# A change to a kernel

A Trainium2 kernel in Tile. Each change is traced through the code before it is run; then its result is given, and at the end why.

## The inputs

From the reference program:

~~~python
D_MODEL = 1024
BATCH = 1
SEQ = 1024
DEPTH = 2
GRID_W = 64
CTX_LEN = 256
MIX_WIDTH = D_MODEL
F_GROUPS = 4
F_CH = MIX_WIDTH // 2 // F_GROUPS
F_WIDTH = F_GROUPS * F_CH
H_DIFF = 4
DH = MIX_WIDTH // 2 // H_DIFF // 2
DV = 2 * DH
QK_WIDTH = H_DIFF * 2 * DH
ATT_WIDTH = H_DIFF * DV
F0 = 0
Q0 = F0 + F_WIDTH
K0 = Q0 + QK_WIDTH
V0 = K0 + QK_WIDTH
G0 = V0 + ATT_WIDTH
EVEN_IN = G0 + MIX_WIDTH
CONV_WIDTH = MIX_WIDTH
CONV_K = 3
ODD_IN = 4 * CONV_WIDTH
N_EVEN = (DEPTH + 1) // 2
N_ODD = DEPTH // 2
ROPE_BASE = 10000.0
Q_BLOCK = 128
EPS = 1e-6
ATTN_SCALE = DH ** -0.5
kernel_name = "hybrid_fourier_diffattn_shortconv_dit"
_drawn_inputs = setup_inputs
def setup_inputs(seed: int = 0) -> dict:
    key = jax.random.key(seed)
    ks = jax.random.split(key, 20)
    f32 = jnp.float32
    D = D_MODEL
    nrm = lambda k, shape, s: (jax.random.normal(k, shape, f32) * s)
    return {
        "x": nrm(ks[0], (BATCH, SEQ, D), 1.0),
        "c": nrm(ks[1], (BATCH, D), 1.0),
        "ctx": nrm(ks[2], (BATCH, CTX_LEN, D), 1.0),
        "c_ctx": nrm(ks[3], (D,), 1.0),
        "norm_g": 1.0 + nrm(ks[4], (DEPTH, D), 0.02),
        "ada_w": nrm(ks[5], (DEPTH, D, 3 * D), D ** -0.5),
        "ada_b": nrm(ks[6], (DEPTH, 3 * D), 0.01),
        "even_w_in": nrm(ks[7], (N_EVEN, D, EVEN_IN), D ** -0.5),
        "even_q_norm": 1.0 + nrm(ks[8], (N_EVEN, DH), 0.02),
        "even_k_norm": 1.0 + nrm(ks[9], (N_EVEN, DH), 0.02),
        "even_lambda_q1": nrm(ks[10], (N_EVEN, DH), 0.1),
        "even_lambda_k1": nrm(ks[11], (N_EVEN, DH), 0.1),
        "even_lambda_q2": nrm(ks[12], (N_EVEN, DH), 0.1),
        "even_lambda_k2": nrm(ks[13], (N_EVEN, DH), 0.1),
        "even_subln": 1.0 + nrm(ks[14], (N_EVEN, DV), 0.02),
        "even_w_out": nrm(ks[15], (N_EVEN, MIX_WIDTH, D), MIX_WIDTH ** -0.5),
        "odd_w_in": nrm(ks[16], (N_ODD, D, ODD_IN), D ** -0.5),
        "odd_conv_w": nrm(ks[17], (N_ODD, CONV_K, CONV_WIDTH), CONV_K ** -0.5),
        "odd_w_out": nrm(ks[18], (N_ODD, CONV_WIDTH, D), CONV_WIDTH ** -0.5),
    }
def setup_inputs(seed=0):
    import zlib
    import numpy as np
    out = dict(_drawn_inputs(seed))
    spreads = {}
    factors = {'even_q_norm': 8.0,
     'even_k_norm': 8.0,
     'even_lambda_q1': 8.0,
     'even_lambda_q2': 3.592,
     'even_subln': 7.583}
    for name, (base, spread) in spreads.items():
        noise = np.random.default_rng([zlib.crc32(name.encode()), seed]).standard_normal(out[name].shape)
        drawn = base * np.exp(spread * noise) if base else spread * noise
        out[name] = __import__('jax').numpy.asarray(drawn.astype(out[name].dtype))
    for name, factor in factors.items():
        out[name] = (out[name] * factor).astype(out[name].dtype)
    return out
~~~

## The kernel

This version passes the check below. Parts that the changes do not touch are left out, as marked.

~~~python
from contextlib import ExitStack
import numpy as np
import concourse.bass as bass
import concourse.tile as tile
from concourse import mybir
F32 = mybir.dt.float32
F32R = mybir.dt.float32r
AF = mybir.ActivationFunctionType
ALU = mybir.AluOpType
AX = mybir.AxisListType
PSUM = bass.MemoryType.PSUM
P = 128
D = 1024
T = 1024
TC = 256
KT = 8
NTC = TC // P
NK = NTC + T // P
NKEY = NK * P
NH = 4
EPS = 1e-6
LAM0 = 0.2
NB = 512
S_C, S_G, S_B, S_CW, S_SUB, S_QG, S_KG, S_L = 0, 16, 32, 80, 104, 105, 169, 233
S_N = 489
def block_kernel(tc, A):
# ... lines 27 to 29 left out
    def opn(name, side="left", space=None):
        kw = dict(name=name, bufs=1, side=side, reuse_waits="tile")
        if space is not None:
            kw["space"] = space
        cm = tc.tile_pool(**kw)
        pools[name] = (cm, cm.__enter__())
        return pools[name][1]
    def cls(*names):
        for n in names:
            pools.pop(n)[0].__exit__(None, None, None)
    f32 = lambda t: t.bitcast(F32)
    const = opn("const")
    wp = opn("w")
    hp = opn("h")
    pst = opn("pst", space=PSUM)
# ... lines 45 to 51 stand in the diff
    nc.sync.dma_start(out=cst, in_=A["cst"])
    sel, ident = cst[:, 0:2], cst[:, 2:2 + P]
    ones = const.tile([P, P], F32, name="ones")
    nc.vector.memset(ones, 1.0)
    mhalf = const.tile([P, 8], F32, name="mhalf")
    nc.vector.memset(mhalf, -0.5)
    ones_dv = const.tile([P, 1], F32, name="ones_dv")
    nc.vector.memset(ones_dv, 1.0 / P)
    xs = [[None] * KT for _ in range(2)]
    def load_x(half):
        for k in range(KT):
            t = hp.tile([P, NB], F32, name="xt", tag="h", bufs=33)
            nc.sync.dma_start(out=t, in_=A["xT"][k, :, half * NB:(half + 1) * NB])
            xs[half][k] = t
    cs = const.tile([P, KT, 32], F32, name="cs")
    nc.vector.memset(cs, 0.0)
    nc.scalar.activation(
        out=cs[:, :, 0:2], in_=small[:, S_C:S_C + 16].rearrange("p (k r) -> p k r", r=2), func=AF.Silu)
    shiftc = [const.tile([P, KT, 2], F32, name=f"shift{L}") for L in range(2)]
    sc = [const.tile([P, KT, 2], F32, name=f"sc{L}") for L in range(2)]
    gate = [const.tile([P, KT], F32, name=f"gate{L}") for L in range(2)]
    bias1 = const.tile([P, 2, KT], F32, name="bias1")
    nc.vector.tensor_scalar(
        out=bias1, in0=small[:, S_B:S_B + 48].rearrange("p (l k) -> p l k", l=2)[:, :, 8:16],
        scalar1=1.0, scalar2=None, op0=ALU.add)
    def ada_load(L, j):
        ts = []
        for q in range(2):
            t = adap.tile([P, 4, NB], F32, name="ada_raw", bufs=3)
            nc.sync.dma_start(out=t, in_=A["ada"][L, j, q])
            ts.append(t)
        return ts
    def ada_block(L, j, ts=None):
        ts = ts or ada_load(L, j)
        ps = pst.tile([P, NB], F32, name="ps_ada", tag="t", bufs=2)
        for kk in range(2):
            for i in range(4):
                k = 2 * i + kk
                nc.tensor.matmul(ps[32 * i:32 * i + 32, :], lhsT=cs[:, k, :], rhs=ts[k // 4][:, k % 4, :],
                                 start=kk == 0, stop=kk == 1)
        ev = adap.tile([P, NB], F32, name="ada_ev", bufs=1)
        nc.scalar.copy(out=ev, in_=ps)
        ps2 = pst.tile([P, 8], F32, name="ps_col", tag="t", bufs=2)
        for b in range(4):
            nc.tensor.matmul(ps2[:, 2 * b:2 * b + 2], lhsT=ev[:, b * P:(b + 1) * P], rhs=sel, start=True, stop=True)
        p3 = ps2.rearrange("p (b r) -> p b r", r=2)
        bb = S_B + 24 * L
        if j < 4:
            ks = slice(2 * j, 2 * j + 2)
            nc.vector.tensor_tensor(
                out=shiftc[L][:, ks, :], in0=p3[:, 0:2, :],
                in1=small[:, bb + 2 * j:bb + 2 * j + 2].unsqueeze(2).broadcast_to([P, 2, 2]), op=ALU.add)
            nc.vector.tensor_tensor(
                out=sc[L][:, ks, :], in0=p3[:, 2:4, :],
                in1=bias1[:, L, ks].unsqueeze(2).broadcast_to([P, 2, 2]), op=ALU.add)
            nc.vector.tensor_tensor(
                out=sc[L][:, ks, :], in0=sc[L][:, ks, :],
                in1=small[:, S_G + 8 * L + 2 * j:S_G + 8 * L + 2 * j + 2].unsqueeze(2).broadcast_to([P, 2, 2]),
                op=ALU.mult)
        else:
            ks = slice(4 * (j - 4), 4 * (j - 4) + 4)
# ... lines 113 to 124 stand in the diff
        nt = n // P
        ps = pst.tile([P, 8], F32, name="ps_ss", tag="t", bufs=2)
        for t in range(nt):
            nc.tensor.matmul(ps[:, t:t + 1], lhsT=acc_sq[:, t * P:(t + 1) * P], rhs=ones[:, 0:1],
                             start=True, stop=True)
        rs = pool.tile([P, 8], F32, name="rs", bufs=2)
        nc.vector.tensor_scalar(out=rs[:, :nt], in0=ps[:, :nt], scalar1=1.0 / width, scalar2=EPS,
                                op0=ALU.mult, op1=ALU.add)
        nc.gpsimd.tensor_tensor(out=rs[:, :nt], in0=rs[:, :nt], in1=mhalf[:, :nt], op=ALU.pow)
        dg = pool.tile([P, NB], F32, name="dg", bufs=1)
        for t in range(nt):
            nc.vector.tensor_scalar(out=dg[:, t * P:(t + 1) * P], in0=ident, scalar1=rs[:, t:t + 1], scalar2=None,
                                    op0=ALU.mult)
        psr = pst.tile([P, NB], F32, name="ps_r", tag="t", bufs=2)
        nc.tensor.matmul(psr[:, :n], lhsT=ones, rhs=dg[:, :n], start=True, stop=True)
        r = pool.tile([P, NB], F32, name=name, bufs=2)
        nc.scalar.copy(out=r[:, :n], in_=psr[:, :n])
        return r
    def sumsq(pool, tiles, n):
        a = pool.tile([P, NB], F32, name="ssq", bufs=2)
        for k, t in enumerate(tiles):
            if k == 0:
                nc.scalar.activation(out=a[:, :n], in_=t, func=AF.Square)
            else:
                s = pool.tile([P, NB], F32, name="sq", bufs=2)
# ... lines 150 to 156 stand in the diff
        nc.scalar.copy(out=hi, in_=x)
# ... lines 158 to 211 stand in the diff
                            op0=ALU.mult)
    nc.vector.tensor_copy(out=gains[:, 1, :], in_=small[:, S_KG:S_KG + 64])
    gt = {}
    for w in range(2):
        t1 = post.tile([P, KT, 64], F32, name=f"gt1_{w}")
        nc.gpsimd.tensor_tensor(out=t1, in0=rope[:, 0], in1=gains[:, w:w + 1, :].broadcast_to([P, KT, 64]),
                                op=ALU.mult)
        t2 = post.tile([P, KT, 64], F32, name=f"gt2_{w}")
        o4 = t2.rearrange("p t (c s j) -> p t c s j", c=2, s=2)
        i4 = rope[:, 1].rearrange("p t (c s j) -> p t c s j", c=2, s=2)
        g4 = gains[:, w, :].rearrange("p (c s j) -> p c s j", c=2, s=2)
        for s in range(2):
            for c in range(2):
# ... lines 225 to 247 stand in the diff
        nc.scalar.activation(out=sq, in_=ps, func=AF.Square)
        s8 = post.tile([P, 8], F32, name="s8", bufs=2)
        nc.vector.tensor_reduce(out=s8, in_=sq.rearrange("p (a d) -> p a d", d=64), op=ALU.add, axis=AX.X)
        nc.gpsimd.tensor_scalar(out=s8, in0=s8, scalar1=1.0 / 64, scalar2=EPS, op0=ALU.mult, op1=ALU.add)
        nc.gpsimd.tensor_tensor(out=s8, in0=s8, in1=mhalf, op=ALU.pow)
        kn = post.tile([P, NB], F32, name="kn", bufs=2)
# ... lines 254 to 266 stand in the diff
            for s in range(2):
# ... lines 268 to 285 stand in the diff
    wchunk(2)
    for tt in range(NTC, NK):
        qk_finish(proj_tok(tt, 2), 0, tt)
    for j in (4, 5):
        ada_block(0, j)
    for j in range(6):
        ada_block(1, j)
    sgd = tc.dram_tile((KT, P, T), F32, name="sgd")
    def proj_feat(w, rhs, half):
        ps = acc.tile([P, NB], F32, name="ps_feat", tag="acc", bufs=6)
        whi, wlo = w
        for k in range(KT):
            a, b = whi[:, k * P:(k + 1) * P], wlo[:, k * P:(k + 1) * P]
            nc.tensor.matmul(ps, lhsT=a, rhs=rhs[half][k][0], start=k == 0, stop=False)
            nc.tensor.matmul(ps, lhsT=a, rhs=rhs[half][k][1], start=False, stop=False)
            nc.tensor.matmul(ps, lhsT=b, rhs=rhs[half][k][0], start=False, stop=k == KT - 1)
        return ps
    for f in range(KT):
# ... lines 304 to 313 stand in the diff
    for i in range(4):
        nc.gpsimd.dma_start(out=tabs[:, i], in_=A["dft"][i])
    ftx = ftab.tile([P, NB + 2], F32R, name="ftx")
    nc.gpsimd.dma_start(out=ftx, in_=A["dftx"])
    zodd, alt = ftx[:, 0:NB], ftx[:, NB:NB + 2]
    cht = ftab.tile([P, 4, P], F32R, name="cht")
    nc.gpsimd.dma_start(out=cht, in_=A["dftc"])
    EO = [ftab.tile([P, 4, NB], F32R, name=f"eo{i}") for i in range(4)]
    wchunk(3)
    for n in range(4):
        psa = proj_tok(NTC + n, 3)
        a = fev.tile([P, NB], F32, name="fa", bufs=2)
        nc.scalar.copy(out=a, in_=psa)
        psb = proj_tok(NTC + n + 4, 3)
        for i, op in enumerate((ALU.add, ALU.subtract)):
            e = fev.tile([P, NB], F32, name=f"fe{i}", bufs=1)
            nc.vector.tensor_tensor(out=e, in0=a, in1=psb, op=op)
# ... lines 331 to 339 stand in the diff
        lo = pool.tile([P, n], F32R, name=name + "l", bufs=bufs)
        nc.vector.tensor_sub(out=lo, in0=src, in1=f32(hi))
        return hi, lo
    for g in range(4):
        cs_ = slice(g * P, (g + 1) * P)
        sg = fev.tile([P, T], F32, name="sgf", bufs=2)
        nc.sync.dma_start(out=sg, in_=sgd[g])
        pc = acc.tile([P, NB], F32, name="ps_gc", tag="acc", bufs=6)
        ps = acc.tile([P, NB], F32, name="ps_gs", tag="acc", bufs=6)
        p5 = pst.tile([P, 8], F32, name="ps_g5", tag="t", bufs=2)
        for i, (pp, th, tl) in enumerate(((pc, 0, 1), (ps, 2, 3))):
            for n in range(4):
                xh, xl = EO[2 * i][:, n, cs_], EO[2 * i + 1][:, n, cs_]
                nc.tensor.matmul(pp, lhsT=xh, rhs=tabs[:, th, n], start=n == 0, stop=False)
                nc.tensor.matmul(pp, lhsT=xh, rhs=tabs[:, tl, n], start=False, stop=False)
                nc.tensor.matmul(pp, lhsT=xl, rhs=tabs[:, th, n], start=False, stop=i == 1 and n == 3)
# ... lines 356 to 361 left out
        ch, cl = split(fev, pc, NB, "gc", 2)
        sh, sl = split(fev, ps, NB, "gs", 2)
        dh, dl = split(fev, p5[:, 0:2], 2, "g5", 2)
        pe = acc.tile([P, NB], F32, name="ps_fe", tag="acc", bufs=6)
        po = acc.tile([P, NB], F32, name="ps_fo", tag="acc", bufs=6)
        p6 = pst.tile([P, 8], F32, name="ps_f5", tag="t", bufs=2)
        for pp, a, b, i, n in ((pe, ch, cl, 0, NB), (po, sh, sl, 2, NB), (p6, dh, dl, 0, 2)):
            nc.tensor.matmul(pp[:, :n], lhsT=cht[:, i], rhs=a, start=True, stop=False)
            nc.tensor.matmul(pp[:, :n], lhsT=cht[:, i + 1], rhs=a, start=False, stop=False)
            nc.tensor.matmul(pp[:, :n], lhsT=cht[:, i], rhs=b, start=False, stop=True)
        e = fev.tile([P, NB], F32, name="fee", bufs=2)
        nc.scalar.copy(out=e, in_=pe)
        nc.vector.tensor_sub(out=fo[g][:, 0:NB], in0=e, in1=po)
        nc.vector.tensor_add(out=fo[g][:, NB:T], in0=e, in1=po)
        nc.vector.tensor_copy(out=fo[g][:, NB:NB + 1], in_=p6[:, 0:1])
# ... lines 377 to 438 stand in the diff
        nc.vector.reciprocal(out=c, in_=z[1])
# ... lines 440 to 457 stand in the diff
        nc.sync.dma_start(out=sg, in_=sgd[f, :, half * NB:(half + 1) * NB])
        o = av.tile([P, NB], F32, name="o", bufs=1)
        nc.scalar.copy(out=o, in_=pav)
        sq = av.tile([P, NB], F32, name="osq", bufs=1)
        nc.gpsimd.tensor_tensor(out=sq, in0=o, in1=o, op=ALU.mult)
        zz = av.tile([P, 4], F32, name="zz", bufs=2)
        nc.gpsimd.tensor_tensor(out=zz, in0=z4, in1=z4, op=ALU.mult)
        nc.gpsimd.tensor_scalar(out=zz, in0=zz, scalar1=EPS, scalar2=None, op0=ALU.mult)
        ps = pst.tile([P, 8], F32, name="ps_ss", tag="t", bufs=2)
        for t in range(4):
            nc.tensor.matmul(ps[:, t:t + 1], lhsT=sq[:, t * P:(t + 1) * P], rhs=ones_dv, start=True, stop=True)
        nc.vector.tensor_tensor(out=zz, in0=ps[:, 0:4], in1=zz, op=ALU.add)
        nc.gpsimd.tensor_tensor(out=zz, in0=zz, in1=mhalf[:, 0:4], op=ALU.pow)
        dg = av.tile([P, NB], F32, name="odg", bufs=1)
        for t in range(4):
            nc.gpsimd.tensor_scalar(out=dg[:, t * P:(t + 1) * P], in0=ident, scalar1=zz[:, t:t + 1], scalar2=None,
                                    op0=ALU.mult)
        psr = pst.tile([P, NB], F32, name="ps_r", tag="t", bufs=2)
        nc.tensor.matmul(psr, lhsT=ones, rhs=dg, start=True, stop=True)
        nc.vector.scalar_tensor_tensor(out=o, in0=o, scalar=g08, in1=psr, op0=ALU.mult, op1=ALU.mult)
        nc.gpsimd.tensor_tensor(out=o, in0=o, in1=sg, op=ALU.mult)
        yh = yao.tile([P, NB], F32R, name="yh", tag="y", bufs=16)
        nc.scalar.copy(out=yh, in_=o)
# ... lines 481 to 486 stand in the diff
    for u in range(2 * NH + 1):
        cur = None
        if u < 2 * NH:
            h, half = divmod(u, 2)
            if half == 0 and h > 0:
# ... lines 492 to 498 stand in the diff
                cur["a4"].append(att_scores(cur["prep"], cur["half"] * 4 + i, cur["z4"][:, i:i + 1]))
            if prev is not None:
                for _ in range((2, 3, 2, 3)[i]):
                    att_av(prev["a4"], prev["prep"][2], pav, kt)
                    kt += 1
        if prev is not None:
            att_finish(prev["h"], prev["half"], pav, prev["z4"])
        if cur is not None and cur["half"] == 1 and cur["h"] < NH - 1:
            nprep = att_prep(cur["h"] + 1)
        prev = cur
    cls("sco", "at", "av")
    acc = opn("acc", space=PSUM)
    yfo = opn("yfo", "right")
    for g in range(4):
        for half in range(2):
            src = fo[g][:, half * NB:(half + 1) * NB]
            yh = yfo.tile([P, NB], F32R, name="yh", tag="y", bufs=16)
            nc.scalar.copy(out=yh, in_=src)
# ... lines 517 to 524 stand in the diff
    x1d = tc.dram_tile((KT, P, T), F32, name="x1d")
    x1 = [[None] * KT for _ in range(2)]
    ssq = [mp.tile([P, NB], F32, name=f"x1ss{half}") for half in range(2)]
# ... lines 528 to 534 stand in the diff
            t = hp.tile([P, NB], F32, name="x1", tag="h", bufs=33)
            nc.vector.scalar_tensor_tensor(out=t, in0=ps, scalar=gate[0][:, f:f + 1], in1=xr, op0=ALU.mult,
                                           op1=ALU.add)
            x1[half][f] = t
            nc.sync.dma_start(out=x1d[f, :, hs], in_=t)
            if f == 0:
                nc.scalar.activation(out=ssq[half], in_=t, func=AF.Square)
            else:
                s = mp.tile([P, NB], F32, name="x1sq", bufs=2)
                nc.scalar.activation(out=s, in_=t, func=AF.Square)
                nc.vector.tensor_add(out=ssq[half], in0=ssq[half], in1=s)
    H1 = [[None] * KT for _ in range(2)]
    for half in range(2):
# ... lines 548 to 569 stand in the diff
        for i, pairs in ((0, ((1, 0, 512), (513, 514, 510), (1023, 512, 1))),
                         (2, ((0, 1, 512), (514, 513, 510), (512, 1023, 1)))):
            for d, q, n in pairs:
# ... lines 573 to 591 stand in the diff
            ps = proj_feat(w, Y1, half)
            o = cp.tile([P, NB], F32, name="out", bufs=2)
# ... lines 594 to 600 stand in the diff
    b = a.view(np.uint32)
    r = (b + 0x7FF + ((b >> 12) & 1)) & np.uint32(0xFFFFF000)
    return r.astype(np.uint32).view(np.float32)
def _split(a):
    h = _hi(a)
    return h, _hi((a - h).astype(np.float32))
def _constants():
# ... lines 608 to 615 left out
    ac = (_PERM % 64).astype(f)[:, None] * fr
    co = np.concatenate([np.cos(ar), np.cos(ar), np.cos(ac), np.cos(ac)], 1)
    si = np.concatenate([-np.sin(ar), np.sin(ar), -np.sin(ac), np.sin(ac)], 1)
    rope = np.stack([co, si]).reshape(2, 8, P, 64).transpose(2, 0, 1, 3).astype(f)
    n, k = np.arange(512)[:, None], np.arange(512)[None, :]
    ang = 2 * np.pi * ((n * k) % 1024) / 1024
    C, S = np.cos(ang), np.sin(ang)
    C[0] = (np.arange(512) % 2 == 0)
    t = []
    for a in (C, S):
        for q in _split(a):
            t.append(q.reshape(4, P, 512).transpose(1, 0, 2))
# ... lines 628 to 635 left out
    return dict(cst=cst, rope=rope, dft=dft, dftx=z, dftc=dftc)
def _layout(i):
    x = {k: np.asarray(v) for k, v in i.items()}
    d = {}
    d["xT"] = x["x"][0][_PERM].T.reshape(8, P, T)
    d["ctxT"] = x["ctx"][0].T.reshape(8, P, TC)
    col = lambda v: v.reshape(-1, P).T
    rep = lambda v: np.broadcast_to(v.reshape(1, -1), (P, v.size))
    cc = np.stack([x["c"][0], x["c_ctx"]], 1).reshape(8, P, 2).transpose(1, 0, 2).reshape(P, 16)
    cw = x["odd_conv_w"][0].T.reshape(8, P, 3).transpose(1, 0, 2).reshape(P, 24)
    d["small"] = np.concatenate(
        [cc, col(x["norm_g"]), col(x["ada_b"]), cw, col(x["even_subln"]), rep(x["even_q_norm"]),
# ... lines 648 to 653 left out
    d["ada"] = np.stack(bl, 1).transpose(0, 1, 2, 4, 3, 5)
# ... lines 655 to 664 left out
def kernel(**inputs):
# ... lines 666 to 668 left out
    arrays, A = {}, {}
    for name, a in _layout(inputs).items():
        arrays[f"in_{name}_dram"] = a
        A[name] = nc.dram_tensor(f"in_{name}_dram", a.shape, mybir.dt.from_np(a.dtype), kind="ExternalInput").ap()
    A["out"] = nc.dram_tensor("out_0_dram", (KT, P, T), F32, kind="ExternalOutput").ap()
# ... lines 674 to 680 left out
~~~

## The check

Each version is built for the chip and then run in the instruction-level simulator with its race detector on. The run must end, and the outputs must be finite and agree with the reference within bounds. A version can fail by a data race, a semaphore race, a deadlock, NaN or inf, wrong values, a read of memory that it has not written, or a refusal by the build. The simulator fills memory that was never written with NaN and refuses most reads of bytes that still belong to an earlier tile. Tile gives a tile its slot at its first write; tiles of one tag take their slots in the order in which the code first writes them, while other ready work may be reordered; a deadlock over slots is found when the kernel is built.

## Change 1, to the kernel above

~~~diff
--- before.py
+++ after.py
@@ -45,7 +45,6 @@
     acc = opn("acc", space=PSUM)
     adap = opn("ada", "right")
     hcp = opn("hc", "right")
-    sup = opn("su", "right")
     small = const.tile([P, S_N], F32, name="small")
     nc.sync.dma_start(out=small, in_=A["small"])
     cst = const.tile([P, 2 + P], F32, name="cst")
@@ -113,12 +112,15 @@
             nc.vector.tensor_tensor(
                 out=gate[L][:, ks], in0=p3[:, :, 0],
                 in1=small[:, bb + 16 + 4 * (j - 4):bb + 16 + 4 * (j - 4) + 4], op=ALU.add)
-    def wload(src, tag="w", n=P * KT, nhi=6, nraw=3):
-        raw = wp.tile([P, n], F32, name="wraw", tag=tag + "r", bufs=nraw)
+    wpools = [[wp, 6, 2]]
+    def wload(src, n=P * KT):
+        pool, nhi, nraw = wpools[0]
+        wpools.append(wpools.pop(0))
+        raw = pool.tile([P, n], F32, name="wraw", bufs=nraw)
         nc.sync.dma_start(out=raw, in_=src)
-        hi = wp.tile([P, n], F32R, name="whi", tag=tag + "h", bufs=nhi)
+        hi = pool.tile([P, n], F32R, name="whi", bufs=nhi)
         nc.scalar.copy(out=hi, in_=raw)
-        lo = wp.tile([P, n], F32R, name="wlo", tag=tag + "l", bufs=nhi)
+        lo = pool.tile([P, n], F32R, name="wlo", bufs=nhi)
         nc.vector.tensor_sub(out=lo, in0=raw, in1=f32(hi))
         return hi, lo
     def rms_bcast(pool, acc_sq, n, width, name):
@@ -150,7 +152,7 @@
                 nc.scalar.activation(out=s[:, :n], in_=t, func=AF.Square)
                 nc.vector.tensor_add(out=a[:, :n], in0=a[:, :n], in1=s[:, :n])
         return a
-    def modulated(x, r, n, L, k, col, pool, tag, bufs):
+    def modulated(x, n, L, k, col, pool, tag, bufs):
         nc.scalar.activation(out=x, in_=x, func=AF.Identity, scale=sc[L][:, k, col:col + 1],
                              bias=shiftc[L][:, k, col:col + 1])
         hi = pool.tile([P, n], F32R, name="hhi", tag=tag, bufs=bufs)
@@ -158,54 +160,20 @@
         lo = pool.tile([P, n], F32R, name="hlo", tag=tag, bufs=bufs)
         nc.vector.tensor_sub(out=lo, in0=x, in1=f32(hi))
         return hi, lo
-    xc = []
-    for k in range(KT):
-        t = hcp.tile([P, TC], F32, name="xc", tag="hc", bufs=17)
-        nc.sync.dma_start(out=t, in_=A["ctxT"][k])
-        xc.append(t)
-    load_x(0)
-    W = {}
-    def wchunk(c):
-        W[c] = [wload(A["wtok"][c, q]) for q in range(4)]
-    ac = sumsq(sup, xc, TC)
-    rc = rms_bcast(sup, ac, TC, D, "rc")
-    for k in range(KT):
-        nc.vector.tensor_mul(out=xc[k], in0=xc[k], in1=rc[:, :TC])
-    a0 = sumsq(sup, xs[0], NB)
-    r0 = rms_bcast(sup, a0, NB, D, "r")
-    for k in range(KT):
-        nc.vector.tensor_mul(out=xs[0][k], in0=xs[0][k], in1=r0)
-    H = [[None] * KT for _ in range(2)]
-    HC = [None] * KT
-    for j in range(4):
-        ada_block(0, j)
-        if j == 0:
-            wchunk(0)
-            load_x(1)
-    for k in range(KT):
-        HC[k] = modulated(xc[k], None, TC, 0, k, 1, hcp, "hc", 17)
-    for k in range(KT):
-        H[0][k] = modulated(xs[0][k], None, NB, 0, k, 0, hp, "h", 33)
-    a1 = sumsq(sup, xs[1], NB)
-    r1 = rms_bcast(sup, a1, NB, D, "r")
-    for k in range(KT):
-        nc.vector.tensor_mul(out=xs[1][k], in0=xs[1][k], in1=r1)
-    for k in range(KT):
-        H[1][k] = modulated(xs[1][k], None, NB, 0, k, 0, hp, "h", 33)
-    cls("su")
     post = opn("post", "right")
-    lw = post.tile([P, 4, 64], F32, name="lw")
+    sup = opn("su", "right")
+    lw = sup.tile([P, 2, 64], F32, name="lw")
     l4 = small[:, S_L:S_L + 256].rearrange("p (v d) -> p v d", v=4)
     l2 = const.tile([P, 2], F32, name="l2")
     neglam = const.tile([P, 1], F32, name="neglam")
-    nc.vector.tensor_mul(out=lw[:, 0:2, :], in0=l4[:, 0:4:2, :], in1=l4[:, 1:4:2, :])
-    nc.vector.tensor_reduce(out=l2, in_=lw[:, 0:2, :], op=ALU.add, axis=AX.X)
+    nc.vector.tensor_mul(out=lw, in0=l4[:, 0:4:2, :], in1=l4[:, 1:4:2, :])
+    nc.vector.tensor_reduce(out=l2, in_=lw, op=ALU.add, axis=AX.X)
     nc.scalar.activation(out=l2, in_=l2, func=AF.Exp)
     nc.vector.tensor_sub(out=neglam, in0=l2[:, 1:2], in1=l2[:, 0:1])
     nc.vector.tensor_scalar(out=neglam, in0=neglam, scalar1=-LAM0, scalar2=None, op0=ALU.add)
     g08 = const.tile([P, 1], F32, name="g08")
     nc.vector.tensor_scalar(out=g08, in0=small[:, S_SUB:S_SUB + 1], scalar1=1.0 - LAM0, scalar2=None, op0=ALU.mult)
-    rope = post.tile([P, 2, KT, 64], F32, name="rope")
+    rope = sup.tile([P, 2, KT, 64], F32, name="rope")
     nc.sync.dma_start(out=rope, in_=A["rope"])
     gains = post.tile([P, 2, 64], F32, name="gains")
     nc.vector.tensor_scalar(out=gains[:, 0, :], in0=small[:, S_QG:S_QG + 64], scalar1=0.125, scalar2=None,
@@ -225,23 +193,23 @@
                 nc.gpsimd.tensor_tensor(out=o4[:, :, c, s, :], in0=i4[:, :, c, s, :],
                                         in1=g4[:, c, 1 - s, :].unsqueeze(1).broadcast_to([P, KT, 16]), op=ALU.mult)
         gt[w] = (t1, t2)
-    kd = tc.dram_tile((NH, P, NK, P), F32, name="kd")
+    kd = tc.dram_tile((2, 2 * NH, P, NK, P), F32, name="kd")
+    qd = tc.dram_tile((2 * NH, P, KT, P), F32, name="qd")
     vd = tc.dram_tile((NH, P, NK, P), F32, name="vd")
-    qd = tc.dram_tile((NH, P, KT, P), F32, name="qd")
-    def hslice(tt):
+    def proj_step(ps, tt, c, k):
         if tt < NTC:
-            return [(HC[k][0][:, tt * P:(tt + 1) * P], HC[k][1][:, tt * P:(tt + 1) * P]) for k in range(KT)]
-        t = tt - NTC
-        half, o = t // 4, (t % 4) * P
-        return [(H[half][k][0][:, o:o + P], H[half][k][1][:, o:o + P]) for k in range(KT)]
+            hh, hl = (a[:, tt * P:(tt + 1) * P] for a in HC[k])
+        else:
+            half, o = divmod(tt - NTC, 4)
+            hh, hl = (a[:, o * P:(o + 1) * P] for a in H[half][k])
+        whi, wlo = (w[:, (k % 2) * NB:(k % 2 + 1) * NB] for w in W[c][k // 2])
+        nc.tensor.matmul(ps, lhsT=hh, rhs=whi, start=k == 0, stop=False)
+        nc.tensor.matmul(ps, lhsT=hh, rhs=wlo, start=False, stop=False)
+        nc.tensor.matmul(ps, lhsT=hl, rhs=whi, start=False, stop=k == KT - 1)
     def proj_tok(tt, c):
         ps = acc.tile([P, NB], F32, name="ps_tok", tag="acc", bufs=6)
-        hs = hslice(tt)
         for k in range(KT):
-            whi, wlo = (w[:, (k % 2) * NB:(k % 2 + 1) * NB] for w in W[c][k // 2])
-            nc.tensor.matmul(ps, lhsT=hs[k][0], rhs=whi, start=k == 0, stop=False)
-            nc.tensor.matmul(ps, lhsT=hs[k][0], rhs=wlo, start=False, stop=False)
-            nc.tensor.matmul(ps, lhsT=hs[k][1], rhs=whi, start=False, stop=k == KT - 1)
+            proj_step(ps, tt, c, k)
         return ps
     def qk_finish(ps, w, tt):
         sq = post.tile([P, NB], F32, name="sqk", bufs=1)
@@ -254,13 +222,11 @@
         k3 = kn.rearrange("p (a d) -> p a d", d=64)
         nc.vector.tensor_tensor(out=k3, in0=ps.rearrange("p (a d) -> p a d", d=64),
                                 in1=s8.unsqueeze(2).broadcast_to([P, 8, 64]), op=ALU.mult)
-        o = post.tile([P, NB], F32, name="ko", bufs=2)
-        o3 = o.rearrange("p (a d) -> p a d", d=64)
-        if w == 1 and tt < NTC:
-            nc.vector.tensor_tensor(out=o3, in0=k3, in1=gains[:, 1:2, :].broadcast_to([P, 8, 64]), op=ALU.mult)
-        else:
+        ctx_ = w == 1 and tt < NTC
+        if not ctx_:
             t = tt - NTC
             t1, t2 = gt[w]
+            o = post.tile([P, NB], F32, name="ko", tag="o", bufs=3)
             o5 = o.rearrange("p (a c s j) -> p a c s j", a=8, c=2, s=2)
             k5 = kn.rearrange("p (a c s j) -> p a c s j", a=8, c=2, s=2)
             g2 = t2[:, t, :].rearrange("p (c s j) -> p c s j", c=2, s=2)
@@ -268,18 +234,76 @@
                 nc.vector.tensor_tensor(out=o5[:, :, :, s, :], in0=k5[:, :, :, 1 - s, :],
                                         in1=g2[:, :, s, :].unsqueeze(1).broadcast_to([P, 8, 2, 16]), op=ALU.mult)
             nc.vector.tensor_tensor(out=k3, in0=k3, in1=t1[:, t:t + 1, :].broadcast_to([P, 8, 64]), op=ALU.mult)
-            nc.vector.tensor_add(out=o, in0=o, in1=kn)
-        if w == 1:
-            dst = kd[:, :, tt, :]
-        else:
-            dst = qd[:, :, tt - NTC, :]
-        nc.sync.dma_start(out=dst.rearrange("h p d -> p h d"), in_=o.rearrange("p (h d) -> p h d", h=NH))
-    for tt in range(NK):
+        for b in range(2):
+            od = post.tile([P, 4, 2, 64], F32, name="od", bufs=2)
+            kb = k3[:, 4 * b:4 * b + 4, :].unsqueeze(2).broadcast_to([P, 4, 2, 64])
+            if ctx_:
+                nc.vector.tensor_tensor(out=od, in0=kb, op=ALU.mult,
+                                        in1=gains[:, 1:2, :].unsqueeze(1).broadcast_to([P, 4, 2, 64]))
+            else:
+                ob = o.rearrange("p (a d) -> p a d", d=64)[:, 4 * b:4 * b + 4, :]
+                nc.vector.tensor_add(out=od, in0=ob.unsqueeze(2).broadcast_to([P, 4, 2, 64]), in1=kb)
+            pt = pst.tile([P, NB], F32, name="ps_t", tag="t", bufs=2)
+            for a in range(4):
+                nc.tensor.transpose(pt[:, a * P:(a + 1) * P], od[:, a].rearrange("p r d -> p (r d)"), ident)
+            th = post.tile([P, NB], F32R, name="th", bufs=2)
+            nc.scalar.copy(out=th, in_=pt)
+            ab = slice(4 * b, 4 * b + 4)
+            v = lambda t: t.rearrange("p (a d) -> p a d", a=4)
+            if w == 1:
+                tl = post.tile([P, NB], F32R, name="tl", bufs=2)
+                nc.vector.tensor_sub(out=tl, in0=pt, in1=f32(th))
+                nc.sync.dma_start(out=kd[0, ab, :, tt, :].rearrange("a p d -> p a d"), in_=v(f32(th)))
+                nc.sync.dma_start(out=kd[1, ab, :, tt, :].rearrange("a p d -> p a d"), in_=v(f32(tl)))
+            else:
+                nc.vector.tensor_sub(out=th[64:128, :], in0=pt[64:128, :], in1=f32(th[64:128, :]))
+                nc.sync.dma_start(out=qd[ab, :, t, :].rearrange("a p d -> p a d"), in_=v(f32(th)))
+    W = {}
+    def wchunk(c):
+        W[c] = [wload(A["wtok"][c, q]) for q in range(4)]
+    HC = [None] * KT
+    H = [[None] * KT for _ in range(2)]
+    def normed(tiles, n):
+        r = rms_bcast(sup, sumsq(sup, tiles, n), n, D, "r")
+        for t in tiles:
+            nc.vector.tensor_mul(out=t, in0=t, in1=r[:, :n])
+    xc = []
+    for k in range(KT):
+        t = hcp.tile([P, TC], F32, name="xc", tag="hc", bufs=17)
+        nc.sync.dma_start(out=t, in_=A["ctxT"][k])
+        xc.append(t)
+    W[0] = [wload(A["wtok"][0, 0])]
+    araw = {0: ada_load(0, 0)}
+    load_x(0)
+    normed(xc, TC)
+    first = list(range(6))
+    accs = [acc.tile([P, NB], F32, name="ps_tok", tag="acc", bufs=6) for _ in first]
+    for j in range(4):
+        if j < 3:
+            W[0].append(wload(A["wtok"][0, j + 1]))
+            araw[j + 1] = ada_load(0, j + 1)
+        ada_block(0, j, araw[j])
+        for k in (2 * j, 2 * j + 1):
+            HC[k] = modulated(xc[k], TC, 0, k, 1, hcp, "hc", 17)
+        if j == 0:
+            normed(xs[0], NB)
+            load_x(1)
+        for k in (2 * j, 2 * j + 1):
+            H[0][k] = modulated(xs[0][k], NB, 0, k, 0, hp, "h", 33)
+        for i, tt in enumerate(first):
+            for k in (2 * j, 2 * j + 1):
+                proj_step(accs[i], tt, 0, k)
+    normed(xs[1], NB)
+    for i, tt in enumerate(first):
+        qk_finish(accs[i], 1, tt)
+    for k in range(KT):
+        H[1][k] = modulated(xs[1][k], NB, 0, k, 0, hp, "h", 33)
+    for tt in range(len(first), NK):
         qk_finish(proj_tok(tt, 0), 1, tt)
     wchunk(1)
     for tt in range(NK):
         ps = proj_tok(tt, 1)
-        v = post.tile([P, NB], F32, name="vo", bufs=2)
+        v = post.tile([P, NB], F32, name="vo", tag="o", bufs=3)
         nc.scalar.copy(out=v, in_=ps)
         nc.sync.dma_start(out=vd[:, :, tt, :].rearrange("h p d -> p h d"),
                           in_=v.rearrange("p (h d) -> p h d", h=NH))
@@ -304,10 +328,12 @@
         w = wload(A["wg"][f])
         for half in range(2):
             ps = proj_feat(w, H, half)
-            s = post.tile([P, NB], F32, name="sg_o", bufs=2)
+            s = post.tile([P, NB], F32, name="sg_o", tag="o", bufs=3)
             nc.scalar.activation(out=s, in_=ps, func=AF.Silu)
             nc.sync.dma_start(out=sgd[f, :, half * NB:(half + 1) * NB], in_=s)
-    cls("post", "hc", "ada")
+    cls("su", "post", "hc", "ada")
+    fop = opn("fo", "right")
+    fo = [fop.tile([P, T], F32, name=f"fo{g}") for g in range(4)]
     ftab = opn("ftab", "right")
     fev = opn("fev", "right")
     tabs = ftab.tile([P, 4, 4, NB], F32R, name="tabs")
@@ -331,9 +357,10 @@
             nc.scalar.copy(out=EO[2 * i][:, n, :], in_=e)
             nc.vector.tensor_sub(out=EO[2 * i + 1][:, n, :], in0=e, in1=f32(EO[2 * i][:, n, :]))
     cls("h", "w", "fev")
-    fop = opn("fo")
+    wp = opn("w")
+    wpools[:] = [[wp, 2, 2]]
+    ap_ = opn("at")
     fev = opn("fev", "right")
-    fo = [fop.tile([P, T], F32, name=f"fo{g}") for g in range(4)]
     def split(pool, src, n, name, bufs=1):
         hi = pool.tile([P, n], F32R, name=name + "h", bufs=bufs)
         nc.scalar.copy(out=hi, in_=src)
@@ -377,62 +404,25 @@
         nc.vector.tensor_mul(out=fo[g], in0=fo[g], in1=sg)
     cls("acc", "fev", "ftab")
     sco = opn("sco", space=PSUM)
-    ap_ = opn("at")
     yao = opn("yao", "right")
     av = opn("av", "right")
-    S = sco.tile([P, 2 * NKEY], F32, name="S")
     Yh, Yl = [[None] * KT for _ in range(2)], [[None] * KT for _ in range(2)]
-    CH = [[(0, 512), (512, 512), (1024, 256)], [(1280, 256), (1536, 512), (2048, 512)]]
-    def att_prep(h):
-        vraw = ap_.tile([P, NKEY], F32, name="vraw", bufs=1)
-        nc.sync.dma_start(out=vraw, in_=vd[h].rearrange("p t d -> p (t d)"))
-        vh = ap_.tile([P, NKEY], F32R, name="vh", bufs=2)
-        nc.scalar.copy(out=vh, in_=vraw)
-        vl = ap_.tile([P, NKEY], F32R, name="vl", bufs=2)
-        nc.vector.tensor_sub(out=vl, in0=vraw, in1=f32(vh))
-        ks, qs = [], []
-        for m in range(2):
-            ms = slice(64 * m, 64 * m + 64)
-            kraw = ap_.tile([P, NK, 2, 64], F32, name="kraw", bufs=1)
-            qraw = ap_.tile([P, KT, 2, 64], F32, name="qraw", bufs=1)
-            for r in range(2):
-                nc.sync.dma_start(out=kraw[:, :, r, :], in_=kd[h, :, :, ms])
-                nc.sync.dma_start(out=qraw[:, :, r, :], in_=qd[h, :, :, ms])
-            kh = ap_.tile([P, NKEY], F32R, name="kh", bufs=3)
-            kl = ap_.tile([P, NKEY], F32R, name="kl", bufs=3)
-            qq = ap_.tile([P, T], F32R, name="qq", bufs=3)
-            for raw, n, isq in ((kraw, NK, False), (qraw, KT, True)):
-                for t0 in range(0, n, 4):
-                    tn = min(4, n - t0)
-                    pt = pst.tile([P, NB], F32, name="ps_t", tag="t", bufs=2)
-                    for t in range(tn):
-                        nc.tensor.transpose(pt[:, t * P:(t + 1) * P],
-                                            raw[:, t0 + t].rearrange("p r d -> p (r d)"), ident)
-                    cc = slice(t0 * P, (t0 + tn) * P)
-                    if isq:
-                        nc.scalar.copy(out=qq[:, cc], in_=pt[:, :tn * P])
-                        nc.vector.tensor_sub(out=qq[64:128, cc], in0=pt[64:128, :tn * P], in1=f32(qq[64:128, cc]))
-                    else:
-                        nc.scalar.copy(out=kh[:, cc], in_=pt[:, :tn * P])
-                        nc.vector.tensor_sub(out=kl[:, cc], in0=pt[:, :tn * P], in1=f32(kh[:, cc]))
-            ks.append((kh, kl))
-            qs.append(qq)
-        return ks, qs, (vh, vl)
+    CH = ((0, 512), (512, 512), (1024, 256))
     def att_scores(prep, qt, z0):
         ks, qs, _ = prep
         qc = slice(qt * P, (qt + 1) * P)
         p, z = [], []
         nm = av.tile([P, 2], F32, name="nm", bufs=3)
         for m in range(2):
-            for c0, cn in CH[m]:
-                kc = slice(c0 - m * NKEY, c0 - m * NKEY + cn)
-                nc.tensor.matmul(S[:, c0:c0 + cn], lhsT=qs[m][:, qc], rhs=ks[m][0][:, kc], start=True, stop=False)
-                nc.tensor.matmul(S[:, c0:c0 + cn], lhsT=qs[m][:, qc], rhs=ks[m][1][:, kc], start=False, stop=True)
-            sm = S[:, m * NKEY:(m + 1) * NKEY]
-            nc.vector.tensor_reduce(out=nm[:, m:m + 1], in_=sm, op=ALU.max, axis=AX.X, negate=True)
-            e = av.tile([P, NKEY], F32, name=f"p{m}", bufs=(6, 2)[m])
+            S = sco.tile([P, NKEY], F32, name="S", bufs=2)
+            for c0, cn in CH:
+                kc = slice(c0, c0 + cn)
+                nc.tensor.matmul(S[:, kc], lhsT=qs[m][:, qc], rhs=ks[m][0][:, kc], start=True, stop=False)
+                nc.tensor.matmul(S[:, kc], lhsT=qs[m][:, qc], rhs=ks[m][1][:, kc], start=False, stop=True)
+            nc.vector.tensor_reduce(out=nm[:, m:m + 1], in_=S, op=ALU.max, axis=AX.X, negate=True)
+            e = av.tile([P, NKEY], F32, name=f"p{m}", bufs=(8, 2)[m])
             zz = z0 if m == 0 else av.tile([P, 1], F32, name="z1", bufs=2)
-            nc.scalar.activation(out=e, in_=sm, func=AF.Exp, bias=nm[:, m:m + 1], accum_out=zz)
+            nc.scalar.activation(out=e, in_=S, func=AF.Exp, bias=nm[:, m:m + 1], accum_out=zz)
             p.append(e)
             z.append(zz)
         c = av.tile([P, 1], F32, name="cc", bufs=2)
@@ -440,18 +430,13 @@
         nc.vector.scalar_tensor_tensor(out=c, in0=c, scalar=neglam, in1=z[0], op0=ALU.mult, op1=ALU.mult)
         nc.vector.scalar_tensor_tensor(out=p[0], in0=p[1], scalar=c, in1=p[0], op0=ALU.mult, op1=ALU.add)
         return p[0]
-    def att_av(a4, vhl, pav, kt):
+    def att_av(a4, v, pav, kt):
         pt = pst.tile([P, NB], F32, name="ps_t", tag="t", bufs=2)
         for i in range(4):
             nc.tensor.transpose(pt[:, i * P:(i + 1) * P], a4[i][:, kt * P:(kt + 1) * P], ident)
-        ah = av.tile([P, NB], F32R, name="ah", bufs=3)
-        nc.scalar.copy(out=ah, in_=pt)
-        al = av.tile([P, NB], F32R, name="al", bufs=3)
-        nc.vector.tensor_sub(out=al, in0=pt, in1=f32(ah))
-        vh, vl = (v[:, kt * P:(kt + 1) * P] for v in vhl)
-        nc.tensor.matmul(pav, lhsT=vh, rhs=ah, start=kt == 0, stop=False)
-        nc.tensor.matmul(pav, lhsT=vl, rhs=ah, start=False, stop=False)
-        nc.tensor.matmul(pav, lhsT=vh, rhs=al, start=False, stop=kt == NK - 1)
+        at = av.tile([P, NB], F32, name="aT", bufs=3)
+        nc.scalar.copy(out=at, in_=pt)
+        nc.tensor.matmul(pav, lhsT=v[:, kt * P:(kt + 1) * P], rhs=at, start=kt == 0, stop=kt == NK - 1)
     def att_finish(h, half, pav, z4):
         f = 4 + h
         sg = av.tile([P, NB], F32, name="sga", bufs=1)
@@ -481,6 +466,20 @@
         yl = yao.tile([P, NB], F32R, name="yl", tag="y", bufs=16)
         nc.gpsimd.tensor_tensor(out=yl, in0=o, in1=f32(yh), op=ALU.subtract)
         Yh[half][f], Yl[half][f] = yh, yl
+    def att_prep(h):
+        v = ap_.tile([P, NKEY], F32, name="v", bufs=2)
+        ks, qs = [], []
+        for m in range(2):
+            a = 2 * h + m
+            qq = ap_.tile([P, T], F32R, name="qq", bufs=3)
+            nc.gpsimd.dma_start(out=qq, in_=qd[a].rearrange("p t d -> p (t d)"))
+            kk = [ap_.tile([P, NKEY], F32R, name=n, bufs=3) for n in ("kh", "kl")]
+            for i in range(2):
+                nc.gpsimd.dma_start(out=kk[i], in_=kd[i, a].rearrange("p t d -> p (t d)"))
+            ks.append(kk)
+            qs.append(qq)
+        nc.sync.dma_start(out=v, in_=vd[h].rearrange("p t d -> p (t d)"))
+        return ks, qs, v
     prev = None
     prep = att_prep(0)
     nprep = None
@@ -492,7 +491,7 @@
                 prep = nprep
             cur = dict(h=h, half=half, prep=prep, a4=[], z4=av.tile([P, 4], F32, name="z4", bufs=2))
         if prev is not None:
-            pav = sco.tile([P, NB], F32, name="ps_av", bufs=1)
+            pav = pst.tile([P, NB], F32, name="ps_av", tag="t", bufs=2)
         kt = 0
         for i in range(4):
             if cur is not None:
@@ -517,8 +516,6 @@
             yl = yfo.tile([P, NB], F32R, name="yl", tag="y", bufs=16)
             nc.vector.tensor_sub(out=yl, in0=src, in1=f32(yh))
             Yh[half][g], Yl[half][g] = yh, yl
-    cls("fo")
-    wp = opn("w")
     hp = opn("h")
     mp = opn("m", "right")
     Y = [[(Yh[half][k], Yl[half][k]) for k in range(KT)] for half in range(2)]
@@ -528,7 +525,7 @@
     for half in range(2):
         hs = slice(half * NB, (half + 1) * NB)
         for f in range(KT):
-            w = wload(A["wo0"][f], nhi=4)
+            w = wload(A["wo0"][f])
             xr = mp.tile([P, NB], F32, name="xr", bufs=2)
             nc.sync.dma_start(out=xr, in_=A["xT"][f, :, hs])
             ps = proj_feat(w, Y, half)
@@ -548,22 +545,32 @@
         r = rms_bcast(mp, ssq[half], NB, D, "r")
         for k in range(KT):
             nc.vector.tensor_mul(out=x1[half][k], in0=x1[half][k], in1=r)
-            H1[half][k] = modulated(x1[half][k], None, NB, 1, k, 0, hp, "h", 33)
-    cls("m", "yfo", "yao")
+            H1[half][k] = modulated(x1[half][k], NB, 1, k, 0, hp, "h", 33)
+    cls("m", "yfo", "yao", "fo")
+    w2 = opn("w2")
+    wpools.append([w2, 2, 1])
     y1p = opn("y1", "right")
     cp = opn("cv", "right")
     Y1 = [[None] * KT for _ in range(2)]
     hsl = [slice(0, NB), slice(NB, T)]
     for ct in range(KT):
-        ws = [wload(A["wodd"][ct, i], nhi=4) for i in (1, 2, 3, 0)]
+        ws = [wload(A["wodd"][ct, i]) for i in (1, 2, 3, 0)]
         u = cp.tile([P, T], F32, name="u", bufs=1)
         s = cp.tile([P, T], F32, name="s", bufs=1)
-        for half in range(2):
-            ps = proj_feat(ws[0], H1, half)
-            nc.scalar.copy(out=u[:, hsl[half]], in_=ps)
-        for half in range(2):
-            ps = proj_feat(ws[1], H1, half)
-            nc.vector.tensor_mul(out=u[:, hsl[half]], in0=u[:, hsl[half]], in1=ps)
+        b = cp.tile([P, T], F32, name="b", bufs=1)
+        order = [(i, half) for half in range(2) for i in range(4)] if ct == 0 else \
+                [(i, half) for i in range(4) for half in range(2)]
+        for i, half in order:
+            ps = proj_feat(ws[i], H1, half)
+            hs = hsl[half]
+            if i == 0:
+                nc.scalar.copy(out=u[:, hs], in_=ps)
+            elif i == 1:
+                nc.vector.tensor_mul(out=u[:, hs], in0=u[:, hs], in1=ps)
+            elif i == 2:
+                nc.scalar.activation(out=s[:, hs], in_=ps, func=AF.Silu)
+            else:
+                nc.vector.tensor_mul(out=b[:, hs], in0=s[:, hs], in1=ps)
         v = cp.tile([P, T], F32, name="v", bufs=1)
         cw = [small[:, S_CW + 3 * ct + i:S_CW + 3 * ct + i + 1] for i in range(3)]
         nc.vector.tensor_scalar(out=v, in0=u, scalar1=cw[1], scalar2=None, op0=ALU.mult)
@@ -573,19 +580,14 @@
                 nc.vector.scalar_tensor_tensor(out=v[:, d:d + n], in0=u[:, q:q + n], scalar=cw[i],
                                                in1=v[:, d:d + n], op0=ALU.mult, op1=ALU.add)
         for half in range(2):
-            ps = proj_feat(ws[2], H1, half)
-            nc.scalar.activation(out=s[:, hsl[half]], in_=ps, func=AF.Silu)
-        nc.vector.tensor_mul(out=v, in0=v, in1=s)
-        for half in range(2):
-            ps = proj_feat(ws[3], H1, half)
-            nc.vector.tensor_mul(out=v[:, hsl[half]], in0=v[:, hsl[half]], in1=ps)
+            nc.vector.tensor_mul(out=v[:, hsl[half]], in0=v[:, hsl[half]], in1=b[:, hsl[half]])
             yh = y1p.tile([P, NB], F32R, name="yh", tag="y", bufs=32)
             nc.scalar.copy(out=yh, in_=v[:, hsl[half]])
             yl = y1p.tile([P, NB], F32R, name="yl", tag="y", bufs=32)
             nc.vector.tensor_sub(out=yl, in0=v[:, hsl[half]], in1=f32(yh))
             Y1[half][ct] = (yh, yl)
     for f in range(KT):
-        w = wload(A["wo1"][f], nhi=4)
+        w = wload(A["wo1"][f])
         for half in range(2):
             xr = cp.tile([P, NB], F32, name="xr1", bufs=2)
             nc.sync.dma_start(out=xr, in_=x1d[f, :, hsl[half]])
@@ -594,7 +596,7 @@
             nc.vector.scalar_tensor_tensor(out=o, in0=ps, scalar=gate[1][:, f:f + 1], in1=xr, op0=ALU.mult,
                                            op1=ALU.add)
             nc.sync.dma_start(out=A["out"][f, :, hsl[half]], in_=o)
-    cls("cv", "y1", "h", "w", "acc", "pst", "const")
+    cls("cv", "y1", "w2", "h", "w", "acc", "pst", "const")
 _PERM = np.concatenate([np.arange(512), [512], np.arange(1023, 512, -1)])
 def _hi(a):
     a = np.ascontiguousarray(a, np.float32)
~~~

### Trace

1. The hunks in order.
   - `su` now opens above `post`.
   - `wload` draws from `wpools`: `[wp, 6, 2]`, later `[wp, 2, 2]` and `[w2, 2, 1]`.
   - `modulated` loses `r`. `lw` and `rope` move to `su`.
   - `kd` becomes (2, 8, P, NK, P) and `qd` becomes (8, P, KT, P).
   - `proj_step` is split out. `qk_finish` now transposes and splits (`od`, `th`, `tl`); `ko`, `vo` and `sg_o` share tag `o`.
   - The prologue interleaves ada blocks, modulation and six open accumulators.
   - `fo` moves to the right side; `w` and `at` open before the DFT loop.
   - `S` becomes two 3-bank tiles, `pav` moves to tag `t`, and AV runs in fp32.
   - The odd layer gains `b` and a new order.

2. Pool stacks. On the right, ada, hc, post, su close as su, post, hc, ada. Then fo, ftab, fev: fev closes and reopens, then fev and ftab close. Then yao and av: av closes, yfo and m open, and the close order is m, yfo, yao, fo. On the left, const, w, at becomes const, w, h, w2, closed w2, h, w. Every close takes the top of its side.

3. Do the `hc` and `h` slots suffice?
   - `hc` starts with 8 `xc`. At k, hi and lo bring the live count to 8+2(k+1)-k: 10 at k=0, 13 at k=3, 17 at k=7, with 17 slots.
   - `h` holds 16 raw tiles before H[0] and peaks at 25. H[1] starts from 24 and peaks at 24+16-7 = 33, with 33 slots.
   Both are exact fits.

4. Can `ada_raw`, `bufs=3`, deadlock? At j=0 tiles 0 and 1 exist and `ada_load(0, 1)` asks for tiles 2 and 3. Tile 3 waits for tile 0, which `ada_block(0, 0)` releases. That block reads `ts[0]`, `ts[1]` and `cs`, none fed by tile 3's DMA. The same holds at j=1 and j=2; at j=3 nothing is loaded. No cycle forms.

5. Six open accumulators. `first` is 0..5: tt 0 and 1 read `HC`, and 2..5 give half 0, o 0..3. At j the steps k=2j and 2j+1 read `W[0][j]`, appended at j-1 or before the loop. `H[0][k]` and `HC[k]` are written just above. Each accumulator has its own 2 KiB bank, so `start=k == 0` clears only its own bits. Tag `acc` has 6 slots, and the seventh tile comes after `qk_finish` has read them.

6. Weights. `W[0]` holds 4 of 6 hi/lo slots. `W[1]` takes two early, and its third waits on matmuls already in the code. In the odd layer four loads alternate wp, w2, wp, w2, giving two each, exactly `nhi`. At ct=0 the half-major order reads each of the four twice before ct=1 overwrites it. Raw tiles free after the copy and subtract.

7. New K/Q layout.
   - `od` is [P,4,2,64]. Transposing `od[:, a]` gives d on partitions 0..63 and again on 64..127, with tokens in columns.
   - For K, `th` is hi and `tl` the residual on both halves. For Q, partitions 64..127 become the residual. Contraction gives (qhi+qlo)·(khi+klo), as in the removed `att_prep`.
   - Index a=4b+local equals 2h+m, and the old slice `64 * m` inside head h names the same columns.
   - `t` is set whenever `ctx_` is false, which covers all of w==0.
   - The DMAs reading into F32R tiles are issued from gpsimd; the Trainium skill's page on DMA bandwidth and descriptors says an F32R destination casts and belongs there.
   - DRAM coverage: K writes tt 0..9, Q writes t 0..7, and both are read in full only after that.

8. PSUM. `pst` has 2 banks and `acc` 6; later `S` takes 5120 bytes, 3 banks, twice, so 8 again. Chunks 0..511, 512..1023 and 1024..1279 each stay in one bank. Does `pav` in tag `t` starve the transposes? pt0 takes one slot, `pav` the other at its first matmul, and pt1 waits only for `aT`'s copy of pt0. `att_finish` copies `pav` to `o`; `ps_ss` uses the free slot, and `ps_r` needs either. The new `att_prep` uses no PSUM. This cycles without a lock.

9. Attention data. `p0` has 8 slots: 4 previous and 4 current. `v` and `at` are both F32, a legal matmul pair, and the fp32 product replaces the three-term split without losing precision. `at` slots: K/Q use 2 per head with 3 slots, and the third and fourth wait for earlier scores. `v` has two slots for two heads.

10. Odd layer. i=0 writes `u`, i=1 multiplies into it, i=2 writes `s`, i=3 writes `b = s * ps`. The product conv(u)·s·ps is only reassociated. Each half is written before it is read.

11. SBUF in bytes for the projection phase.
   - const about 4608; w 2·4096+12·4096 = 57344; h 33·2048 = 67584; ada 26624; hc 17408.
   - post: gains 512, gt 8192, sqk 2048, s8 64, kn 4096, o 6144, od 4096, th 4096, tl 4096 = 33344.
   - su: lw 512, rope 4096, ssq 4096, sq 4096, rs 64, dg 2048, r 4096 = 19008.
   - Total about 225920.
   DFT start: 129536 + fo 16384 + ftab 69664 + fev 8192 = 223776. The attention phase is about 197500, the final one about 207400.

12. Which limit applies? The Trainium skill's SBUF page gives 224 KiB active, 229376 bytes, and about 208 KiB, 212992, once a 16 KiB descriptor scratch is reserved. Both totals lie under the first and over the second. The old peaks, 209984 and 211488, fit either. A third raw slot would give 230016, just over 229376. Construction of `nc`, which would fix the reservation, is among the lines left out. This question stays open.

13. Weighing. Slots, banks, indices, accumulation groups and arithmetic all close. The riskiest new access is `pav` sharing tag `t`, closed by `aT`'s copy freeing the other slot. The remaining exposure is a build refusal for space if the full scratch is reserved. The forecast is a pass, with that as the main doubt.

Verdict before the run: it passes the check (chance of passing: 66 in 100).

### Result

The version was refused by the build.

~~~text
ValueError: Not enough space for pool "su" with 18.5625 kb per partition, max_allocated=0 in MemoryType.SB. There was 5.78125 kb per partition left
  Pool allocated at kernel.py:35
  line 677, in kernel: block_kernel(tc, A)
  line 599, in block_kernel: cls("cv", "y1", "w2", "h", "w", "acc", "pst", "const")
  line 39, in cls: pools.pop(n)[0].__exit__(None, None, None)
~~~

## Trying a fix

Step 12 names this limit. Step 11's 206912 bytes below `su` plus the 5.78125 kb left make 212832; `su` needs 18.5625 kb, 13088 bytes too many. The DFT start, 223776, would overrun too. With `nhi` 4, one `wchunk` still fits and both totals lose 16384.

~~~diff
--- before.py
+++ after.py
@@ -113,5 +113,5 @@
                 out=gate[L][:, ks], in0=p3[:, :, 0],
                 in1=small[:, bb + 16 + 4 * (j - 4):bb + 16 + 4 * (j - 4) + 4], op=ALU.add)
-    wpools = [[wp, 6, 2]]
+    wpools = [[wp, 4, 2]]
     def wload(src, n=P * KT):
         pool, nhi, nraw = wpools[0]
~~~

The projection phase falls to 209536 bytes and the DFT start to 207392, both under 212832; the last phase stays near 207360. Four hi and four lo slots hold exactly one `wchunk`. The next chunk's first tile waits only for matmuls that stand earlier in the code, so no slot cycle forms. What remains is a fault that the refusal hid, in the new attention layout or in a left-out line. Chance of passing: 77 in 100.

The patched version passed the check.

The run confirms that both phases now fit in the build and that the check passes; the patched version was not run on a chip. The second overflow, at the DFT start, was never refused on its own and rests on the count. The patch cures the fault. It gives up the two slot pairs that let part of the next `wchunk` load early. Moving `fo` back to the left, above the new `w`, would by the count cure the DFT start only; its close would then have to come before `hp = opn("h")`, since pools close from the top of their side. That variant was not run.

## Why change 1 failed

The deciding rule is per-partition capacity: every pool open at one time must fit together, and the limit follows from the message. The passing kernel kept within it because `cls("su")` came before `post = opn("post", "right")`, and `fop = opn("fo")` came only after `cls("h", "w", "fev")`. The same rule decides the DFT start, where `fo` now stands beside `h` and the first `w`.

On a chip. The build refuses this version, so no program exists and nothing reaches a chip.

The trace in hindsight. Steps 12 and 13 went wrong. Step 11's two totals were correct, and step 12 saw that both exceed 212992. It then left the limit open, because the construction of `nc` is not printed, and step 13 turned that into a pass. The SBUF page of the Trainium skill sets 16 KiB aside for the descriptor scratch on trn2, and `nc.gpsimd.dma_start(out=tabs[:, i], in_=A["dft"][i])` shows that this kernel uses the software descriptor path.

The old peaks, 209984 and 211488, fit both limits and so gave no support to the larger one. Nor did the remark about a third raw slot reaching 230016. Step 2 noted the new nesting but did not set it against the old order of closing and opening.

The slot counts in steps 3, 4 and 6 recount correctly for the failing version; in the patched version `W[0]` fills all four slots and `W[1]` takes none early. Step 9 has a small slip that does not affect the result: with three slots for `qq`, `kh` and `kl`, the third tile of each takes the free slot, and only the fourth waits for earlier scores.

To carry over. When a change makes pools that used to follow each other coexist, add up each phase's pools in bytes and hold the sum to the roughly 208 KiB per partition left after the descriptor scratch, not to 224 KiB.
